# A change to a kernel

A Trainium2 kernel in raw Bass. Each change is traced through the code before it is run; then its result is given, and at the end why.

## The inputs

From the reference program:

~~~python
D_MODEL = 1024
BATCH = 1
SEQ = 256
DEPTH = 1
DEC_BATCH = 1
DEC_SEQ = 64
PAST_LEN = 128
CHUNK = 64
GLA_HEADS = 4
GLA_DK = D_MODEL // 2 // GLA_HEADS
GLA_DV = D_MODEL // GLA_HEADS
GLA_RANK = 16
GLA_GATE_NORM = 16.0
GLA_NORM_EPS = 1e-5
RWKV_HEAD = 64
RWKV_DIM = D_MODEL
RWKV_HEADS = RWKV_DIM // RWKV_HEAD
RWKV_W_RANK = 64
RWKV_A_RANK = 64
RWKV_G_RANK = 128
RWKV_GN_EPS = 64e-5
SSM_INNER = 2 * D_MODEL
SSM_HEADDIM = 64
SSM_HEADS = SSM_INNER // SSM_HEADDIM
SSM_GROUPS = 4
SSM_STATE = 128
SSM_CONV = 4
SSM_CONV_DIM = SSM_INNER + 2 * SSM_GROUPS * SSM_STATE
SSM_NORM_EPS = 1e-5
N_EXPERTS = 64
TOP_K = 8
N_EXPERT_GROUPS = 8
TOPK_GROUPS = 4
D_EXPERT = D_MODEL // 4
D_SHARED = D_EXPERT
ROUTED_SCALE = 2.5
MOE_BLOCK = 256
DN_ALPHA = (2.0 * DEPTH) ** 0.25
DN_BETA = (8.0 * DEPTH) ** -0.25
LN_EPS = 1e-5
N_GATE = 3 * D_MODEL
GLA_PROJ = 2 * GLA_HEADS * GLA_DK + 2 * GLA_HEADS * GLA_DV + GLA_RANK
SSM_PROJ = SSM_INNER + SSM_CONV_DIM + SSM_HEADS
~~~

The reference program's inputs, by name, type and shape:

~~~text
x_prompt: float32 [1, 256, 1024]
x_sample: float32 [1, 64, 1024]
state_gla: float32 [1, 1, 4, 128, 256]
state_rwkv: float32 [1, 1, 16, 64, 64]
state_rwkv_shift: float32 [1, 1, 1, 3328]
state_ssm: float32 [1, 1, 32, 64, 128]
state_ssm_conv: float32 [1, 1, 3, 3072]
ln_in_g: float32 [1024]
ln_in_b: float32 [1024]
w_in: float32 [1, 1024, 14640]
gla_wa2: float32 [1, 16, 512]
gla_ba: float32 [1, 512]
gla_norm_g: float32 [1, 256]
gla_wo: float32 [1, 1024, 1024]
rwkv_mu: float32 [1, 3328]
rwkv_w0: float32 [1, 1024]
rwkv_w2: float32 [1, 64, 1024]
rwkv_a0: float32 [1, 1024]
rwkv_a2: float32 [1, 64, 1024]
rwkv_g2: float32 [1, 128, 1024]
rwkv_k_k: float32 [1, 1024]
rwkv_k_a: float32 [1, 1024]
rwkv_r_k: float32 [1, 16, 64]
rwkv_ln_g: float32 [1, 1024]
rwkv_ln_b: float32 [1, 1024]
rwkv_wo: float32 [1, 1024, 1024]
ssm_conv_w: float32 [1, 4, 3072]
ssm_conv_b: float32 [1, 3072]
ssm_dt_bias: float32 [1, 32]
ssm_a_log: float32 [1, 32]
ssm_d: float32 [1, 32]
ssm_norm_g: float32 [1, 2048]
ssm_wo: float32 [1, 2048, 1024]
w_out: float32 [1, 1024, 1024]
ln1_g: float32 [1, 1024]
ln1_b: float32 [1, 1024]
w_router: float32 [1, 1024, 64]
router_bias: float32 [1, 64]
exp_w1: float32 [1, 64, 1024, 256]
exp_w3: float32 [1, 64, 1024, 256]
exp_w2: float32 [1, 64, 256, 1024]
sh_w1: float32 [1, 1024, 256]
sh_w3: float32 [1, 1024, 256]
sh_w2: float32 [1, 256, 1024]
ln2_g: float32 [1, 1024]
ln2_b: float32 [1, 1024]
~~~

## The kernel

This version passes the check below. Parts that the changes do not touch are left out, as marked.

~~~python
import concourse.bass as bass
from concourse import mybir
from contextlib import ExitStack
FP32 = mybir.dt.float32
I32 = mybir.dt.int32
ALU = mybir.AluOpType
ACT = mybir.ActivationFunctionType
AX = mybir.AxisListType
D = 1024
KT = D // 128
NTOK = 320
TT3 = 3
L = 64
NCH = NTOK // L
NPC = NCH - 1
HIST = 3
CW = HIST + L
# ... lines 18 to 20 left out
T_Z = 51
T_GLA = 67
T_GATE = 91
NT = 115
# ... lines 25 to 30 stand in the diff
N_RW = PRE + HEAD_R
N_S0 = N_RW + NCH * FILL
N_SSM = N_S0 + HEAD_S
N_G0 = N_SSM + NCH * FILL_S
N_GLA = N_G0 + HEAD_G
assert N_GLA + NPC * FILL_G == NT and N_S0 >= T_GLA and N_G0 >= T_GATE
V_MU, V_W0, V_A0, V_KK, V_KA, V_RK, V_LNG, V_LNB = 0, 26, 34, 42, 50, 58, 66, 74
V_BA, V_GNG, V_CW, V_CB, V_SNG, V_DSK, V_DTB, V_ALOG, V_TOK8 = 82, 86, 88, 184, 208, 224, 240, 241, 242
NV = 245
C_ID, C_ONE, C_BLK, C_M2, C_ML, C_E, C_RST, C_LH, C_PM, C_SEL, C_TRI, C_IOTA = (
    0, 128, 256, 384, 512, 576, 640, 1152, 1280, 1296, 1328, 1456)
NC = 1456 + NTOK
# ... lines 43 to 45 left out
NE, TOPK, NG, DE = 64, 8, 8, 256
CAP = 64
NP = NE // 2
SENT = NP - 2
NBLK = NTOK // CAP
FETCHED = (6, 11, 16, 21, 26)
SLOTS = NTOK * TOPK
MIX_ORDER = (0, 2, 3, 1)
STEP_ORDER = (0, 2, 1, 3)
MERGE_BANKS = ((0, 1, 2, 2), (3, 5, 4, 4))
def hybrid_layer(nc, io):
    ctx = ExitStack()
    with ctx:
        sems = {}
        def sem(name):
            if name not in sems:
                sems[name] = ctx.enter_context(nc.semaphore(name))
            return sems[name]
# ... lines 64 to 66 left out
        PS = ctx.enter_context(nc.psum_tensor("PS", [128, 8, 512], FP32))
        def sb(name, *shape):
            return ctx.enter_context(nc.sbuf_tensor(name, [128, *shape], FP32))
        CON = sb("constants", NC)
        VEC = sb("feature_vectors", NV)
        HISTS = sb("history", NT, 2, HIST)
        H0 = sb("h0", TT3, D)
        H0T = sb("h0T", KT, NTOK)
        REGION = sb("region", 53100 - (NC + NV + NT * 6 + TT3 * D + KT * NTOK))
# ... lines 76 to 78 left out
        at = [0]
# ... lines 80 to 89 left out
        def shaped(v, *shape):
            names = "abcd"[:len(shape)]
            if len(shape) <= 1:
                return v
            return v.rearrange(f"p ({' '.join(names)}) -> p {' '.join(names)}",
                               **{k: s for k, s in zip(names[1:], shape[1:])})
# ... lines 96 to 114 left out
        WR = take(RING, KT, 128)
        STG = take(RING, NCH, CW)
        OT = take(32, NTOK)
        mixer_base = at[0]
# ... lines 119 to 140 left out
        WSUM = [shaped(v, 4, KT // 2, 128) for v in (spare[:, 0:2048], tail)]
# ... lines 142 to 144 left out
        KH = KT // 2
        def quad_sum(b):
            return shaped(PS[:, b, 0:NTOK // 2], NCH, L // 2)
# ... lines 148 to 151 left out
        def pair_weights(p):
            return (EARLY, WR)[p // 2 % 2], 2 * (p % 2)
        def quad_out(i, j):
            return STG[:, i, :, HIST + 32 * j:HIST + 32 * j + 32]
        at[0] = mixer_base
# ... lines 157 to 160 left out
        T1, AB, LB, DT, AC, SELL = take(L), take(L), take(L), take(L), take(L), take(32)
# ... lines 162 to 165 left out
        assert at[0] <= REGION.shape[1], at[0]
        SUMS4 = [bank(0 if c == NPC else 3, 4, L, n=256) for c in range(NCH)]
        at[0] = mixer_base
        UG, UA, WA2 = take(24, L), take(L), take(512)
        T4, AB4, LB4, CS4, EG, EI, EE, QD, KI, KE, RG4 = (take(4, L) for _ in range(11))
        VT, KET, SCT, SG, O8, SQO, RR = take(4, 128), take(2, 128), take(2, L), take(4, 256), take(8, L), take(8, L), take(8, L)
# ... lines 172 to 177 stand in the diff
        W2 = [[v[:, 4096:6144] for v in pair] for pair in slot]
        ROWS = [shaped(REGION[:, (24576 if k < 3 else 0) + k % 3 * 4096:][:, 0:4096], 4, D) for k in range(6)]
# ... lines 180 to 189 stand in the diff
        assert at[0] <= REGION.shape[1], at[0]
        LN1 = Y
        LN2H = shaped(XE.rearrange("p a b -> p (a b)"), 2, 512)
        at[0] = 36864
        WRT, RB, SCO, CHO, TIE3 = take(KT, NE), take(NE), take(3, NE), take(3, NE), take(3, NE)
        SBI, CTOT = take(3, NE), take(NE)
        TOP, GSC, GM, CNT3 = take(3, NG, 8), take(3, 8), take(3, 8), take(3)
        assert at[0] <= 36864 + 768 + 1024
        HF = HISTS.rearrange("p a b c -> p (a b c)")
        TRK = shaped(HF[:, 0:192], 3, NE)
        HID, HIDT = HF[:, 0:256], shaped(HF[:, 256:512], 2, 128)
        HT = H0T.rearrange("p a b -> p (a b)")
# ... lines 202 to 207 stand in the diff
        IDX = ctx.enter_context(nc.sbuf_tensor("row_index", [128, 2], I32))
        FLAG = ctx.enter_context(nc.sbuf_tensor("overflow", [128, 1], I32))
        SKIP = 4096
        def sum_rows(e, k):
# ... lines 212 to 218 left out
                e.tensor_tensor(ACC[:, t, :], ACC[:, t, :], rw[:, 0], ALU.add)
            else:
                e.tensor_copy(ROWS[k][64:128, 0, 0:512], rw[:, 0, 512:D])
                e.drain()
# ... lines 223 to 229 stand in the diff
            e.wait_ge(sem("flag"), 1)
            return e.value_load(FLAG[0:1, 0:1], min_val=0, max_val=1)
        def rows_in_at(c):
            return c // 2 * 16 + (16 if c % 2 else 48)
        LNB = shaped(REGION[:, lnb_base:lnb_base + 2 * D], 2, D)
        BN = shaped(REGION[:, mixer_base + 2 * D:mixer_base + 2 * D + 36], 3, 2, 6)
        MV = shaped(REGION[:, mixer_base + 2 * D + 36:mixer_base + 2 * D + 42], 3, 2)
        RS = REGION[:, mixer_base + 2 * D + 42:mixer_base + 2 * D + 45]
        GBR = REGION[0:16, mixer_base + 2 * D + 48:mixer_base + 2 * D + 176]
        GB = REGION[:, mixer_base + 2 * D + 176:mixer_base + 2 * D + 192]
# ... lines 240 to 246 left out
        def _(sp):
            x = io['x'].rearrange("t p d -> p t d")
# ... lines 249 to 251 left out
            def weights(m, i, first=False):
                n = m * RING + i
                if not first:
                    sp.wait_ge(sem("tile_done"), n - RING + 1)
                sp.dma_start(WR[:, i, :, :], io['w_in'][n, :, :, :]).then_inc(sem(f"weights_in{i}"), 16)
            for i in range(RING):
                nc.sync.sem_inc(sem(f"weights_in{i}"), 48)
                weights(0, i, first=True)
            sp.dma_start(CON[:, 128:], io['consts'][:, 128:]).then_inc(sem("consts_in_or_rows_kept"), 16)
            sp.dma_start(VEC[:, :], io['vecs']).then_inc(sem("vectors_in"), 16)
            sp.dma_start(HISTS[:, :, :, :], io['hist']).then_inc(sem("vectors_in"), 16)
            def paired(p):
                ring, a = pair_weights(p)
                for k in range(2):
                    n = RING + 2 * p + k
                    if p > 1:
                        sp.wait_ge(sem("tile_done"), n - 2 * RING + 1)
                    landed = f"early_in_or_rows_in{a + k}" if ring is EARLY else f"weights_in{a + k}"
                    sp.dma_start(ring[:, a + k, :, :], io['w_in'][head_row(n), :, :, :]).then_inc(sem(landed), 16)
            for p in range(2):
                paired(p)
            for k in range(2):
                sp.dma_start(LNB[:, k, :], io['lnv'][k:k + 1, :].to_broadcast([128, D])).then_inc(sem("ln_in"), 16)
# ... lines 275 to 277 left out
            sp.dma_start(G2, io['small_w'][:, 2 * D:3 * D]).then_inc(sem("small_w_in"), 16)
            def paired_out(p):
                for n in (RING + 2 * p, RING + 2 * p + 1):
                    i = n % RING
                    if n < T_MISC:
                        sp.wait_ge(sem("tile_mixed"), n + 1)
                        sp.dma_start(ut[head_row(n), :, :, HIST:CW], CV[:, i]).then_inc(sem(f"store_done{i}"), 16)
                    elif n < T_XBC:
                        sp.wait_ge(sem("tile_moved"), n + 3)
                        sp.dma_start(ut[n, :, :, :], STG[:, i, :, :]).then_inc(sem(f"store_done{i}"), 16)
            def stored(e):
                for i in range(RING):
                    sp.wait_ge(sem(f"store_done{i}"), 16 * ((e - 1 - i) // RING + 2))
            def first_rows(a, e, landed):
                sp.dma_start(USS[:, 0, a:e], ut[a:e, :, 0, HIST:CW].rearrange("t p w -> p t w")).then_inc(sem(landed), 16)
# ... lines 293 to 313 left out
            def chunk_rows(c):
# ... lines 315 to 317 left out
                sp.dma_start(USS[:, c % 2], ut[0:26, :, c, HIST:CW].rearrange("t p w -> p t w")).then_inc(sem(f"rw_us{c % 2}"), 16)
# ... lines 319 to 321 left out
            def state_out(s):
                sp.wait_ge(sem("rw_state"), NPC + 1 + s)
                sp.dma_start(io['out_rwkv'][s], SS).then_inc(sem("state_out"), 16)
# ... lines 325 to 329 left out
            for s in range(2):
                sp.dma_start(io['out_shift'][s], SHO[:, s]).then_inc(sem("last_rows_out"), 16)
# ... lines 332 to 340 left out
            sp.dma_start(SS, io['st_rwkv']).then_inc(sem("state_in"), 16)
            fill_weights(NPC, range(RING, FILL))
            def conv_rows(c):
                if c > 0:
                    sp.wait_ge(sem("ss_bcs"), c + 1)
                sp.dma_start(XC, ut[T_XBC:T_XBC + 24, :, c, HIST:CW].rearrange("t p w -> p t w")).then_inc(sem("conv_in"), 16)
            def dt_rows(c):
                sp.wait_ge(sem("rows_free"), c + 1)
                sp.dma_start(UM, ut[T_MISC, :, c, HIST:CW]).then_inc(sem("rows_in"), 16)
# ... lines 350 to 358 left out
            for s in range(2):
                sp.dma_start(io['out_conv'][s], CVO[:, s]).then_inc(sem("last_rows_out"), 16)
# ... lines 361 to 363 left out
            for i in range(RING):
                sp.wait_ge(sem(f"store_done{i}"), 16 * (N_S0 // RING + 1))
            def z_rows(c):
                sp.wait_ge(sem("ss_z_free"), c + 1)
                sp.dma_start(UZ, ut[T_Z:T_Z + 16, :, c, HIST:CW].rearrange("t p w -> p t w")).then_inc(sem("ss_z_in"), 16)
# ... lines 369 to 378 left out
            sp.dma_start(io['out_ssm'][0], SN).then_inc(sem("state_out"), 16)
            sp.wait_ge(sem("state_out"), 48)
            sp.dma_start(SN, io['st_ssm']).then_inc(sem("state_in"), 16)
# ... lines 382 to 384 left out
            sp.dma_start(io['out_ssm'][1], SN).then_inc(sem("state_out"), 16)
            weights((N_GLA - 1) // RING, (N_GLA - 1) % RING)
            sp.wait_ge(sem("phase_over"), ENG * 3)
            sp.dma_start(WA2, io['small_w'][:, 3 * D:3 * D + 512]).then_inc(sem("small_w_in"), 16)
            for i in range(RING):
                sp.wait_ge(sem(f"store_done{i}"), 16 * ((T_GATE - 1 - i) // RING + 2))
            def gla(c):
                sp.wait_ge(sem("rows_free"), c + (NCH + 2))
                sp.dma_start(UA, ut[T_MISC, :, c, HIST:CW]).then_inc(sem("rows_in"), 16)
                sp.wait_ge(sem("gate_silu"), c + NCH)
                sp.dma_start(UG, ut[T_GLA:T_GLA + 24, :, c, HIST:CW].rearrange("t p w -> p t w")).then_inc(sem("rows_in"), 16)
                for f in range(FILL_G if c is not NPC else 0):
                    weights(c * (FILL_G // RING) + (N_GLA + f) // RING, (N_GLA + f) % RING)
            def gla_out(s):
                sp.wait_ge(sem("gl_state"), (NPC if s == 0 else NCH) + 1)
                sp.dma_start(io['out_gla'][s], SG).then_inc(sem("state_out"), 16)
                sp.wait_ge(sem("state_out"), 64 + 16 * (s + 1))
            for c in range(NPC):
                gla(c)
            gla(NPC)
# ... lines 405 to 412 stand in the diff
                mixer_weights(1, q, NT + 1 + k)
            for k in range(2):
                sp.dma_start(LN1[:, k, :], io['lnv'][2 + k:3 + k, :].to_broadcast([128, D])).then_inc(sem("ln_in"), 16)
            gla_out(1)
            sp.wait_ge(sem("phase_over"), ENG * 4)
            for i in range(RING):
                sp.wait_ge(sem(f"store_done{i}"), 16 * ((NT + RING - 1 - i) // RING + 1))
# ... lines 420 to 445 stand in the diff
            sp.dma_start(slot[1][1], io['moe_w'][NE, :, :]).then_inc(sem("x_rest_or_shared_in"), 16)
            def up_weights(e, r, i):
                sp.dma_start(W13[r][i], io['moe_w'][e, :, 0:4096]).then_inc(sem(f"weights_in{r}"), 16)
            def down_weights(e, r, i):
                sp.dma_start(W2[r][i], io['moe_w'][e, :, 4096:6144]).then_inc(sem(DOWN_IN[r]), 16)
# ... lines 451 to 470 left out
            for k in range(2):
                sp.dma_start(LN2[:, k, :], io['lnv'][4 + k:5 + k, :].to_broadcast([128, D])).then_inc(sem("ln_in"), 16)
            def rows_in(k):
# ... lines 474 to 478 left out
                sp.dma_start(ROWS[k][0:128 if k < 4 else 64], rows).then_inc(sem(f"early_in_or_rows_in{k}"), 16)
# ... lines 480 to 501 left out
            for k, t in enumerate((1, 0)):
                sp.wait_ge(sem("scaled"), k + 1)
                sp.dma_start(io['out_y'][t], ACC[:, t, :]).then_inc(sem("y_out"), 16)
            sp.wait_ge(sem("scaled"), TT3)
            for h in range(2):
                sp.dma_start(io['out_y'][2, 0:64, 512 * h:512 * h + 512], head(ACC, h)[:, 2, 0:512]).then_inc(sem("y_out"), 16)
            sp.wait_ge(sem("y_out"), 16 * (TT3 + 1))
        @block.tensor
        def _(pe):
            mm, turned = nc.tensor.matmul, nc.tensor.transpose
            def project_part(m, i, ks):
                n = m * RING + i
                if ks[0] == 0:
                    pe.wait_ge(sem(f"weights_in{i}"), (m + 1) * 16)
                    pe.wait_ge(sem("tile_moved"), RING + 2 if n in (PRE, PRE + 1) else n + 1)
                for k in ks:
                    last = mm(PS[:, 6 + i % 2, 0:NTOK], WR[:, i, k, :], H0T[:, k, :], start=(k == 0), stop=(k == KT - 1))
                if ks[-1] == KT - 1:
                    last.then_inc(sem("tile_done"), 1)
            def project(m, i):
                project_part(m, i, range(KT))
            def project_pair(m, p):
                pair = m * 4 + p
                u = p % 2
                ring, a = pair_weights(p)
                b = a + 1
                X, Z, W = (quad_sum(3 * u + x) for x in range(3))
                def product(out, lhs, rhs, start, freed=False):
                    for k in range(KH):
                        last = mm(out, lhs(k), rhs(k), start=start and k == 0, stop=k == KH - 1, skip_group_check=True)
                        if freed and k < 2:
                            last.then_inc(sem("tile_done"), 1)
                    last.then_inc(sem("quad"), 1)
                for i in (a, b):
                    if p < 2:
                        pe.wait_ge(sem(f"early_in_or_rows_in{i}"), m * 16 + 16)
                    else:
                        pe.wait_ge(sem(f"weights_in{i}"), m * 16 + 80)
                pe.wait_ge(sem("quads_out"), pair + 1)
                product(X, lambda k: ring[:, a, k, :], lambda k: H0H[:, k, 0], True)
                product(Z, lambda k: ring[:, b, KH + k, :], lambda k: TSUM[:, 3, k], True)
                pe.wait_ge(sem("weights_summed"), pair + 1)
                pe.wait_ge(sem("quad_kept"), pair * 4 + 1)
                product(X, lambda k: WSUM[u][:, 1, k], lambda k: TSUM[:, 1, k], False)
                pe.wait_ge(sem("quad_kept"), pair * 4 + 2)
                product(Z, lambda k: ring[:, a, KH + k, :], lambda k: H0H[:, KH + k, 0], True)
                product(W, lambda k: WSUM[u][:, 0, k], lambda k: TSUM[:, 0, k], True, True)
                pe.wait_ge(sem("quad_kept"), pair * 4 + 3)
                product(X, lambda k: WSUM[u][:, 2, k], lambda k: TSUM[:, 2, k], False)
                pe.wait_ge(sem("quad_kept"), pair * 4 + 4)
# ... lines 552 to 563 left out
            pe.wait_ge(sem("tile_moved"), 2)
# ... lines 565 to 575 left out
            for i in range(2):
                first_part(i, slice(128, NTOK)).then_inc(sem("tile_done"), 1)
            for i in range(2, RING):
                project(0, i)
            pe.wait_ge(sem("token_sums"), 1)
# ... lines 581 to 791 left out
            def gla(c):
# ... lines 793 to 809 left out
                if c is NPC:
                    pe.wait_ge(sem("tile_moved"), NT + 2)
# ... lines 812 to 848 left out
                if c is NPC:
                    pe.drain().then_inc(sem("phase_over"), 1)
                    merge_part(1, 0, 3)
                    merge_part(1, 2, 4)
            pe.wait_ge(sem("small_w_in"), 64)
            def merge_part(d, q, b):
                pe.wait_ge(sem(f"weights_in{q}"), d * 16 + 16 * ((NT + RING - 1 - q) // RING + 1))
                for k in range(KT):
                    last = mm(PS[:, b, 0:NTOK], WR[:, q, k, :], OT[:, 8 * q + k, :],
                              start=(k == 0 and q < 3), stop=(k == KT - 1 and q != 2))
                last.then_inc(sem("tile_done"), 1)
            for c in range(NPC):
# ... lines 861 to 883 stand in the diff
                              start=(k == 0), stop=(k == KT - 1))
            last.then_inc(sem("w_out_done"), 1)
            pe.wait_ge(sem("x_last_or_values_or_router_in"), 64)
            def w_out(t, h):
                for k in range(KT):
                    last = mm(PS[:, 2 * t + h, :], MG[:, k, t * 128:t * 128 + 128], WOUT[:, k, h * 512:h * 512 + 512],
# ... lines 890 to 896 left out
            def logits(t):
                pe.wait_ge(sem("h0T_ready"), EVICTED + TT3 - t)
                for k in range(KT):
                    for q in range(2 if t < 2 else 1):
                        o = t * 128 + 64 * q
                        last = mm(head(PS, q)[:, 2 * t, 0:NE], H0T[:, k, o:o + 64], WRT[:, k, :], start=(k == 0), stop=(k == KT - 1))
                last.then_inc(sem("logits"), 1)
            w13 = shaped(W13[1][1], KT, 512)
# ... lines 905 to 910 left out
            w_out(1, 1).then_inc(sem("w_out_done"), 1)
# ... lines 912 to 915 left out
            w_out(0, 1).then_inc(sem("w_out_done"), 1)
# ... lines 917 to 936 left out
            last.then_inc(sem("places"), 1)
# ... lines 938 to 980 left out
            def hidden(n, r, loads):
                pe.wait_ge(sem("x_left"), n + 2)
                pe.wait_ge(sem(f"weights_in{r}"), loads * 32 + 16 * mixer_loads(r))
# ... lines 984 to 1007 left out
            def combine(t, p, first=False, last=False):
                w = 128 if t < 2 else 64
                for h in range(2):
                    out = PS[:, back[t][h], :] if t < 2 else head(PS, h)[:, back[t][h], :]
                    done = mm(out, OH[:, p].rearrange("p a b -> p (a b)")[:, t * 128:t * 128 + w],
# ... lines 1013 to 1020 left out
            def fetched_half(n, h):
                if h == 0:
                    pe.wait_ge(sem("x_left"), n + 1)
                    pe.wait_ge(sem("fetched"), 16 * (FETCHED.index(n) + 1))
# ... lines 1025 to 1075 left out
        def _(act):
            def a_(out, in_, f, **kw):
                return nc.scalar.activation(out, in_, f, **kw)
# ... lines 1079 to 1096 left out
                    nc.scalar.sem_inc(sem("tile_moved"), 2)
# ... lines 1098 to 1103 left out
                act.wait_ge(sem("tile_done"), n + 1)
# ... lines 1105 to 1117 left out
                act.drain().then_inc(sem("tile_moved"), 1)
# ... lines 1119 to 1124 left out
                act.wait_ge(sem("tile_moved"), n + 3)
                act.dma_start(ut[n, :, :, :], STG[:, i, :, :]).then_inc(sem(f"store_done{i}"), 16)
            def keep(p, made, x, region):
                act.wait_ge(sem("quad"), 7 * p + made)
                a_(kept(p % 2, x), region, ACT.Copy)
                act.drain().then_inc(sem("quad_kept"), 1)
            def edges(n):
                i = n % RING
                act.wait_ge(sem(f"store_done{i}"), (n // RING + 1) * 16)
# ... lines 1134 to 1144 left out
            def paired_edges(p):
                act.wait_ge(sem("quads_out"), p + 3)
                for n in (RING + 2 * p, RING + 2 * p + 1):
                    edges(n)
                act.drain().then_inc(sem("tile_moved"), 2)
            for n in range(RING):
                move(n // RING, n % RING, False)
            for p in range(PAIRS):
                X, Z, W = (quad_sum(3 * (p % 2) + x) for x in range(3))
# ... lines 1154 to 1238 left out
            act.drain().then_inc(sem("gates_ready"), 1)
            nc.scalar.sem_inc(sem("ss_bcs"), 1)
# ... lines 1241 to 1286 left out
            def gla(c):
# ... lines 1288 to 1294 left out
                a_(VT, bank(1, 4, 128), ACT.Copy)
# ... lines 1296 to 1311 left out
                fill(3)
                root(RG4, "variance", NCH + one, "rstd")
            for c in range(NPC):
# ... lines 1315 to 1326 stand in the diff
                w = 128 if t < 2 else 64
                act.wait_ge(sem("h_turned"), 2 * TT3 - t)
                a_(H0T[:, :, t * 128:t * 128 + w], banks(2 * t, 2, KT, 128)[:, :, 0:w], ACT.Copy)
                act.drain().then_inc(sem("h0T_ready"), 1)
            def score(t):
                w = 128 if t < 2 else 64
                act.wait_ge(sem("logits"), TT3 - t)
                a_(SCO[0:w, t, :], PS[0:w, 2 * t, 0:NE], ACT.Sigmoid)
# ... lines 1335 to 1348 left out
            nc.scalar.sem_inc(sem("x_left"), 1)
# ... lines 1350 to 1391 left out
        def _(dve):
            def tt(out, a, b, op):
                return dve.tensor_tensor(out, a, b, op)
# ... lines 1395 to 1399 left out
            mul, add, sub, mx = ALU.mult, ALU.add, ALU.subtract, ALU.max
            def layer_norm(X, t, g, b, n_ln, BN=BN, MV=MV, RS=RS, w=128, eps=1e-5):
                X, BN, MV, RS, g, b = X[0:w], BN[0:w], MV[0:w], RS[0:w], g[0:w], b[0:w]
# ... lines 1403 to 1462 left out
            nc.vector.sem_inc(sem("token_sums"), 1)
# ... lines 1464 to 1466 left out
            nc.vector.sem_inc(sem("quads_out"), 2)
# ... lines 1468 to 1470 left out
                dve.wait_ge(sem("tile_moved"), n + 3)
# ... lines 1472 to 1475 left out
            def quads(p):
                u, a, b = p % 2, 2 * (p % 2), 2 * (p % 2) + 1
                X, Z, W = (quad_sum(3 * u + x) for x in range(3))
                dve.wait_ge(sem("quad"), 7 * p + 4)
                dve.wait_ge(sem("quad_kept"), 4 * p + 1)
                tt(quad_out(a, 0), kept(u, 0), Z, add)
                dve.wait_ge(sem("quad"), 7 * p + 6)
                dve.wait_ge(sem("quad_kept"), 4 * p + 4)
                for j in range(2):
                    tt(quad_out(b, j), kept(u, 2 + j), X, add)
                dve.wait_ge(sem("quad"), 7 * p + 7)
                tt(quad_out(a, 1), kept(u, 1), W, add)
                dve.drain().then_inc(sem("quads_out"), 1)
            def paired_shift(n):
                i, row = n % RING, head_row(n)
                dve.wait_ge(sem("tile_moved"), n + 3)
# ... lines 1492 to 1500 left out
            nc.vector.sem_inc(sem("rw_state"), 1)
# ... lines 1502 to 1509 left out
                dve.wait_ge(sem("tile_moved"), n + 3)
# ... lines 1511 to 1687 left out
            def neg_exp_a():
                dve.wait_ge(sem("gates_ready"), 1)
                ts(NA, NA, -1.0, None, mul)
            nc.vector.sem_inc(sem("ss_z_free"), 1)
# ... lines 1692 to 1715 left out
            def ssm(c):
# ... lines 1717 to 1752 left out
                nc.vector.sem_inc(sem("ss_z_free"), 1)
# ... lines 1754 to 1779 left out
            nc.vector.sem_inc(sem("rows_free"), 1)
            nc.vector.sem_inc(sem("gl_out"), 1)
            def gla(c):
# ... lines 1783 to 1805 left out
                nc.vector.sem_inc(sem("rows_free"), 1)
# ... lines 1807 to 1831 left out
                tt(OT[:, 8:16, bass.ds(c * L, L)], O8, RR, mul)
# ... lines 1833 to 1838 left out
            def merge(d, of, done):
                dve.wait_ge(sem("tile_done"), done)
                dve.wait_ge(sem("gates_ready"), d + 2)
                b = [PS[:, k, 0:NTOK] for k in of]
                tt(MG[:, d, :], b[0], GTF[:, d + 8, :], mul)
                tt(MTMP[:, 0], b[1], GTF[:, d, :], mul)
                tt(MTMP[:, 1], b[2], GTF[:, d + 16, :], mul)
                dve.drain()
                tt(MG[:, d, :], MG[:, d, :], MTMP[:, 0], add)
                dve.drain()
                tt(MG[:, d, :], MG[:, d, :], MTMP[:, 1], add)
# ... lines 1850 to 1859 stand in the diff
            def h1(t):
                dve.wait_ge(sem("w_out_done"), TT3 - t)
                if t == 2:
# ... lines 1863 to 1872 left out
                nc.vector.sem_inc(sem("h_ready"), 1)
            def wide(ap, n):
                return ap.to_broadcast([128, TT3, n])
            def choose(out, x, th, k, tie, rank, n):
# ... lines 1877 to 1879 left out
                dve.tensor_reduce(CNT3, out, AX.X, add)
                for t in range(TT3):
                    dve.tensor_tensor_scan(rank[:, t], tie[:, t], CON[:, C_ONE:C_ONE + n], 0.0, add, mul)
# ... lines 1883 to 1932 left out
            nc.vector.sem_inc(sem("shared_free"), 2)
# ... lines 1934 to 1942 left out
            dve.wait_ge(sem("places"), 1)
# ... lines 1944 to 1963 left out
            for t in range(2):
# ... lines 1965 to 1967 left out
                nc.vector.sem_inc(sem("shared_free"), 1)
# ... lines 1969 to 1973 left out
            nc.vector.sem_inc(sem("shared_free"), 1)
            nc.vector.sem_inc(sem("y_left"), 1)
            nc.vector.sem_inc(sem("y_right"), 1)
            nc.vector.sem_inc(sem("rows_out"), 2)
# ... lines 1978 to 2018 left out
                dve.drain().then_inc(sem("y_left"), 1)
            def turned_back(p):
                ts(OH[:, p].rearrange("p a b -> p (a b)")[:, 0:NTOK], CON[:, C_IOTA:C_IOTA + NTOK], TKI[:, p:p + 1],
# ... lines 2022 to 2028 stand in the diff
                for i in range(2):
                    e = 2 * FETCHED[0] + i
                    step = 2 * (FETCHED[1] - FETCHED[0])
# ... lines 2032 to 2039 left out
            for n in range(NP):
# ... lines 2041 to 2043 left out
                if n + 2 in FETCHED:
                    nc.vector.sem_inc(sem("onehot"), 1)
# ... lines 2046 to 2080 left out
            with dve.If(more > 0):
                dve.memset(ROWS[0][:, 0, :], 0.0)
                dve.drain().then_inc(sem("cleared"), 1)
                with dve.Fori(0, NP) as m:
                    for b in range(NBLK - 1):
                        n = m * (NBLK - 1) + (NP + b)
                        onehot(m, b % 2, b + 1)
                        x_step(n, b % 2, True, True)
# ... lines 2089 to 2095 stand in the diff
            dve.drain()
            dve.wait_ge(sem("ln_in"), 96)
            for t in range(TT3):
                dve.bn_aggr(MV2[:, t, :], BN2[:, t, :, :].rearrange("p a b -> p (a b)"))
# ... lines 2100 to 2104 left out
            for t in (1, 0, 2):
# ... lines 2106 to 2109 left out
                stt(x, x, MV2[:, t, 0:1], gb[:, 0, :], sub, mul)
# ... lines 2111 to 2116 left out
        def _(pool):
            ptt, mul, add, sub = pool.tensor_tensor, ALU.mult, ALU.add, ALU.subtract
            flat = lambda x: x.rearrange("p a b -> p (a b)")
            def weight_sums(p):
                u = p % 2
                ring, a = pair_weights(p)
                b = a + 1
                S1, S2, S3, S4 = (flat(WSUM[u][:, x]) for x in range(4))
                A11, A12, A21, A22 = (flat(ring[:, i, k * KH:k * KH + KH, :]) for i in (a, b) for k in range(2))
                for i in (a, b):
                    if ring is EARLY:
                        pool.wait_ge(sem(f"early_in_or_rows_in{i}"), p // 4 * 16 + 16)
                    else:
                        pool.wait_ge(sem(f"weights_in{i}"), p // 4 * 16 + 80)
                if p > 1:
                    pool.wait_ge(sem("quad"), 7 * p - 7)
# ... lines 2133 to 2138 left out
                pool.drain().then_inc(sem("weights_summed"), 1)
# ... lines 2140 to 2152 left out
            nc.gpsimd.sem_inc(sem("rows_free"), 1)
# ... lines 2154 to 2189 left out
            def store(n):
                if T_XBC <= n < T_XBC + 24:
                    pool.wait_ge(sem("tile_mixed"), n)
                    pool.dma_start(ut[n, :, :, HIST:CW], CV[:, n % RING]).then_inc(sem(f"conv_stored{n % RING}"), 16)
# ... lines 2194 to 2200 left out
            for c in range(NCH):
                pool.wait_ge(sem("ss_xs"), c + 1)
                if c > 0:
                    pool.wait_ge(sem("ss_yz"), c)
# ... lines 2205 to 2211 stand in the diff
                pool.wait_ge(sem("y_right"), n + 2)
                nc.gpsimd.sem_inc(sem("rows_taken"), 1)
                fetched = isinstance(n, int) and n in FETCHED
                places = IDXF[:, FETCHED.index(n):FETCHED.index(n) + 1] if fetched else IDX[:, p:p + 1]
                pool.indirect_dma_start(slots[:, :], bass.IndirectOffsetOnAxis(ap=places, axis=0),
# ... lines 2217 to 2219 left out
                nc.gpsimd.sem_inc(sem("rows_out"), 1)
# ... lines 2221 to 2228 left out
            for n in range(SENT):
                if n in (3, *FETCHED[:-1]):
                    fetch_rows((3, *FETCHED).index(n))
                scatter(n // 2, n % 2, n)
            more = overflowed(pool)
            with pool.If(more > 0):
                pool.wait_ge(sem("tokens"), TT3)
                nc.gpsimd.sem_inc(sem("rows_out"), 2)
# ... lines 2237 to 2267 left out
def _layout(i):
# ... lines 2269 to 2291 left out
    for at, name in ((V_MU, 'rwkv_mu'), (V_W0, 'rwkv_w0'), (V_A0, 'rwkv_a0'), (V_KK, 'rwkv_k_k'), (V_KA, 'rwkv_k_a'),
                     (V_RK, 'rwkv_r_k'), (V_LNG, 'rwkv_ln_g'), (V_LNB, 'rwkv_ln_b'), (V_BA, 'gla_ba'),
                     (V_GNG, 'gla_norm_g'), (V_CB, 'ssm_conv_b'), (V_SNG, 'ssm_norm_g')):
# ... lines 2295 to 2313 left out
    wo = np.zeros((8, 4, 128, 8, 128), f)
# ... lines 2315 to 2319 left out
    a['w_out'] = np.ascontiguousarray(_tiles(g['w_out'], D)[0])
# ... lines 2321 to 2342 left out
def kernel(**inputs):
# ... lines 2344 to 2349 left out
    io = {k: nc.dram_tensor(k, v.shape, _mybir.dt.from_np(v.dtype), kind="ExternalInput").ap() for k, v in a.items()}
    for n, s in _OUTS:
        io['out_' + n] = nc.dram_tensor('out_' + n, s, _mybir.dt.float32, kind="ExternalOutput").ap()
# ... lines 2353 to 2365 left out
~~~

## The check

Each version is built for the chip and then run in the instruction-level simulator with its race detector on. The run must end, and the outputs must be finite and agree with the reference within bounds. A version can fail by a data race, a semaphore race, a deadlock, NaN or inf, wrong values, a read of memory that it has not written, or a refusal by the build. The simulator fills memory that was never written with NaN and refuses most reads of bytes that still belong to an earlier tile.

## Change 1, to the kernel above

~~~diff
--- before.py
+++ after.py
@@ -25,6 +25,9 @@
 RING = 4
 PRE = 28
 PAIRS = (PRE - RING) // 2
+UNITS = 12
+UNIT_ORDER = (0, 2, 3, 1)
+GATE_OF = (8, 0, 16, 16)
 HEAD_R, FILL = 4, 8
 HEAD_S, FILL_S = 4, 4
 HEAD_G, FILL_G = 3, 4
@@ -172,6 +175,7 @@
         mixer_end = max(at[0], 24576)
         at[0] = mixer_base
         GT = take(24, NCH, L)
+        gates_end = at[0]
         GTF = GT.rearrange("p t c w -> p t (c w)")
         slot = [[REGION[:, (2 * r + i) * 6144:(2 * r + i) * 6144 + 6144] for i in range(2)] for r in range(3)]
         W13 = [[v[:, 0:4096] for v in pair] for pair in slot]
@@ -180,10 +184,12 @@
         assert mixer_base + 24 * NTOK <= mixer_end
         at[0] = mixer_end
         MG, MTMP, WOUT = take(8, NTOK), take(2, NTOK), take(KT, D)
+        wout_end = at[0]
         assert at[0] <= 36864
         at[0] = 36864
         OH, XE, Y, ACC = take(2, 3, 128), take(KT, 128), take(2, D), take(3, D)
         PLACE, INFO, SIL, GA = take(3, NE), take(3, 2 * NE), take(256), take(2)
+        acc_end = 36864 + 768 + KT * 128 + 2 * D + 3 * D + 3 * NE + 6 * NE + 256
         TKI, BN2, MV2, RS2 = take(2), take(3, 2, 6), take(3, 2), take(3)
         CNT, FLAGW = take(1), take(1)
         BN1, MV1, RS1 = BN2, MV2, RS2
@@ -202,6 +208,34 @@
         SHID, LN2 = shaped(HT[:, 0:2 * NTOK], 2, NTOK), shaped(HT[:, 0:2 * D], 2, D)
         XR, OHF = HT[:, 0:D], shaped(HT[:, 2 * D:2 * D + 384], 3, 128)
         INFOF = shaped(HT[:, 2 * D + 384:2 * D + 474], 3, len(FETCHED), 2, 3)
+        PIECE = 4 * 160
+        acc_base = 36864 + 768 + KT * 128 + 2 * D
+        assert acc_base + 6 * PIECE <= acc_end and RING * NCH * CW >= 2 * PIECE
+        STGF = STG.rearrange("p a b c -> p (a b c)")
+        places = {0: [REGION[:, acc_base + k * PIECE:][:, 0:PIECE] for k in range(3)],
+                  2: [REGION[:, acc_base + k * PIECE:][:, 0:PIECE] for k in range(3, 6)],
+                  3: [HT[:, k * PIECE:(k + 1) * PIECE] for k in range(3)],
+                  1: [HT[:, 3 * PIECE:4 * PIECE], STGF[:, 0:PIECE], STGF[:, PIECE:2 * PIECE]]}
+        OTS = {q: OT[:, 8 * q:8 * q + 8].rearrange("p k (h w) -> p k h w", h=2) for q in range(4)}
+        MSUM = {q: [shaped(places[q][0], KH, 160), shaped(places[q][1], KH, 160), OTS[q][:, 0:KH, 1],
+                    shaped(places[q][2], KH, 160)] for q in range(4)}
+        sum_at = ((gates_end, gates_end + 512, wout_end), (36864, 36864 + 512, 36864 + 1024))
+        assert gates_end + 1024 <= mixer_end and wout_end + 512 <= 36864 and 1536 <= 768 + KT * 128
+        USUM = [[shaped(REGION[:, o:o + 512], KH, 128) for o in offs] for offs in sum_at]
+        UKEPT = [HF[:, 0:640], MTMP.rearrange("p a b -> p (a b)")]
+        WOS = WOUT.rearrange("p a b -> p (a b)")[:, 0:4 * KT * 128].rearrange("p (r k f) -> p r k f", r=RING, k=KT)
+        def unit_weights(u):
+            if u in (0, 1, 4, 5):
+                return WOS, (2 * (u % 2), 2 * (u % 2) + 1), (u // 4 + PAIRS // 4 + 1) * 16
+            n = {2: 0, 3: 0, 6: 1, 7: 1, 8: 2, 9: 2, 10: 3, 11: 3}[u]
+            return WR, ((0, 2), (3, 1))[u % 2], n
+        def unit_in(u, i):
+            ring, _, n = unit_weights(u)
+            if ring is WOS:
+                return f"early_in_or_rows_in{i}", n
+            return f"weights_in{i}", 16 * ((NT + RING - 1 - i) // RING + 3 + n)
+        def unit_feature(u):
+            return 2 + u // 4 * 2, UNIT_ORDER[u % 4]
         GAF = ctx.enter_context(nc.sbuf_tensor("fetched_gates", [128, len(FETCHED)], FP32))
         IDXF = ctx.enter_context(nc.sbuf_tensor("fetched_places", [128, len(FETCHED)], I32))
         TOKF = ctx.enter_context(nc.sbuf_tensor("fetched_tokens", [128, len(FETCHED)], I32))
@@ -223,7 +257,7 @@
                 e.tensor_tensor(ACC[:, 2, 0:512], ACC[:, 2, 0:512], ROWS[k][:, 0, 0:512], ALU.add)
             return e.drain()
         def mixer_loads(q):
-            return (NT + RING - 1 - q) // RING + 8
+            return (NT + RING - 1 - q) // RING + 6
         DOWN_IN = ("weights_in3", "gates_in0", "gates_in1")
         DOWN_BASE = (16 * mixer_loads(3), 192, 192)
         def overflowed(e):
@@ -405,8 +439,16 @@
             def mixer_weights(d, q, done):
                 sp.wait_ge(sem("tile_done"), done)
                 sp.dma_start(WR[:, q, :, :], io['wo'][d, q, :, :, :]).then_inc(sem(f"weights_in{q}"), 16)
+            def load_unit(u, done):
+                d, q = unit_feature(u)
+                ring, slots_of, _ = unit_weights(u)
+                for k, i in enumerate(slots_of):
+                    sp.wait_ge(sem("tile_done"), done[k])
+                    sp.dma_start(ring[:, i, :, :], io['wo'][d + k, q, :, :, :]).then_inc(sem(unit_in(u, i)[0]), 16)
             for q in MIX_ORDER:
                 mixer_weights(0, q, NT)
+            for u in range(2):
+                load_unit(u, (NT, NT))
             gla_out(0)
             sp.dma_start(SG, io['st_gla']).then_inc(sem("state_in"), 16)
             for k, q in enumerate(MIX_ORDER[:3]):
@@ -420,26 +462,26 @@
             def gates(d, p):
                 for g in range(3):
                     sp.dma_start(GT[:, 8 * g + d, :, :], ut[T_GATE + 8 * g + d, :, :, HIST:CW]).then_inc(sem(f"gates_in{p}"), 16)
-            def merge_weights(d, of):
-                for q in of:
-                    k = STEP_ORDER.index(q)
-                    mixer_weights(d + (q != 1), q, d * 4 + (NT + k))
-            def merge_loads(d, p):
+            def freed(u):
+                return NT + 2 * RING + 2 * u + 2
+            gates(0, 0)
+            load_unit(2, (NT + 4, NT + 5))
+            gates(1, 1)
+            mixer_weights(1, 1, NT + 6)
+            for d in (2, 3):
                 sp.wait_ge(sem("gates_ready"), d)
-                gates(d, p)
-                merge_weights(d, STEP_ORDER)
-            gates(0, 0)
-            merge_weights(1, STEP_ORDER[:2])
-            gates(1, 1)
-            merge_weights(1, STEP_ORDER[2:])
-            sp.dma_start(WOUT, io['w_out']).then_inc(sem("w_out_in"), 16)
-            with sp.Fori(1, 3) as d2:
-                for p in range(2):
-                    merge_loads(d2 * 2 + p, p)
-            merge_loads(6, 0)
-            sp.wait_ge(sem("gates_ready"), 7)
-            gates(7, 1)
-            merge_weights(7, (1,))
+                gates(d, d % 2)
+            load_unit(3, (NT + 7, NT + 8))
+            for u in range(4, UNITS):
+                if u == 8:
+                    sp.wait_ge(sem("tile_done"), freed(5))
+                    sp.dma_start(WOUT, io['w_out']).then_inc(sem("w_out_in"), 16)
+                old = u - 4 if u < 8 else u - 2
+                load_unit(u, (freed(old), freed(old)))
+                if u < 8:
+                    sp.wait_ge(sem("gates_ready"), u)
+                    gates(u, u % 2)
+            sp.wait_ge(sem("tile_done"), freed(UNITS - 1))
             sp.dma_start(WRT, io['w_router']).then_inc(sem("x_last_or_values_or_router_in"), 16)
             sp.dma_start(RB, io['router_bias'].to_broadcast([128, NE])).then_inc(sem("x_last_or_values_or_router_in"), 16)
             sp.wait_ge(sem("merged"), 8)
@@ -861,23 +903,45 @@
                 gla(c)
             gla(NPC)
             pe.wait_ge(sem("phase_over"), ENG * 4)
-            def merge_step(d, p):
-                pe.wait_ge(sem("merged"), d)
-                for q in STEP_ORDER:
-                    merge_part(d + (q != 1), q, (MERGE_BANKS[p] if q == 1 else MERGE_BANKS[1 - p])[q])
+            def merge_unit(u):
+                p, q = PAIRS + u, UNIT_ORDER[u % 4]
+                ring, (a, b), _ = unit_weights(u)
+                X, Z, W = (PS[:, 3 * (u % 2) + x, 0:160] for x in range(3))
+                S1, S2, S4 = USUM[u % 2]
+                def product(out, lhs, rhs, start, freed=False):
+                    for k in range(KH):
+                        last = mm(out, lhs(k), rhs(k), start=start and k == 0, stop=k == KH - 1, skip_group_check=True)
+                        if freed and k < 2:
+                            last.then_inc(sem("tile_done"), 1)
+                    last.then_inc(sem("quad"), 1)
+                for i in (a, b):
+                    pe.wait_ge(sem(unit_in(u, i)[0]), unit_in(u, i)[1])
+                pe.wait_ge(sem("quads_out"), p + 1)
+                product(X, lambda k: ring[:, a, k, :], lambda k: OTS[q][:, k, 0], True)
+                product(Z, lambda k: ring[:, b, KH + k, :], lambda k: MSUM[q][3][:, k], True)
+                pe.wait_ge(sem("weights_summed"), p + 1)
+                pe.wait_ge(sem("quad_kept"), p * 4 + 1)
+                product(X, lambda k: S2[:, k], lambda k: MSUM[q][1][:, k], False)
+                pe.wait_ge(sem("quad_kept"), p * 4 + 2)
+                product(Z, lambda k: ring[:, a, KH + k, :], lambda k: OTS[q][:, KH + k, 0], True)
+                product(W, lambda k: S1[:, k], lambda k: MSUM[q][0][:, k], True)
+                pe.wait_ge(sem("quad_kept"), p * 4 + 3)
+                product(X, lambda k: ring[:, b, k, :], lambda k: MSUM[q][2][:, k], False, True)
+                pe.wait_ge(sem("quad_kept"), p * 4 + 4)
+                product(W, lambda k: S4[:, k], lambda k: OTS[q][:, KH + k, 1], False)
             merge_part(0, 1, 1)
             merge_part(1, 3, 4)
-            for q in STEP_ORDER:
-                merge_part(1 + (q != 1), q, MERGE_BANKS[q == 1][q])
-            with pe.Fori(1, 3) as d2:
-                for p in range(2):
-                    merge_step(d2 * 2 + p, p)
-            merge_step(6, 0)
-            merge_part(7, 1, MERGE_BANKS[1][1])
-            pe.wait_ge(sem("merged"), 7)
+            merge_part(1, 1, 5)
+            pe.wait_ge(sem("merged"), 1)
+            pe.wait_ge(sem("token_sums"), 2)
+            merge_unit(0)
+            pe.wait_ge(sem("merged"), 2)
+            pe.wait_ge(sem("token_sums"), 3)
+            for u in range(1, UNITS):
+                merge_unit(u)
             pe.wait_ge(sem("w_out_in"), 16)
             for k in range(KT):
-                if k == KT - 1:
+                if k == KT - 2:
                     pe.wait_ge(sem("merged"), 8)
                 for h in range(2):
                     last = mm(head(PS, h)[:, 6 + h, :], MG[:, k, 256:NTOK], WOUT[:, k, h * 512:h * 512 + 512],
@@ -1315,12 +1379,27 @@
                 gla(c)
             gla(NPC)
             meet(act, 4)
-            with act.Fori(0, 4) as d2:
-                for p in range(2):
-                    act.wait_ge(sem(f"gates_in{p}"), d2 * 48 + 48)
-                    g = GTF.rearrange("p (g d) w -> p g d w", g=3)[:, :, d2 * 2 + p, :]
-                    a_(g, g, ACT.Sigmoid)
-                    act.drain().then_inc(sem("gates_ready"), 1)
+            def open_gates(d):
+                act.wait_ge(sem(f"gates_in{d % 2}"), d // 2 * 48 + 48)
+                g = GTF.rearrange("p (g d) w -> p g d w", g=3)[:, :, d, :]
+                a_(g, g, ACT.Sigmoid)
+                act.drain().then_inc(sem("gates_ready"), 1)
+            def keep_unit(u, made, x, region):
+                act.wait_ge(sem("quad"), 7 * (PAIRS + u) + made)
+                a_(UKEPT[u % 2][:, 160 * x:160 * x + 160], region, ACT.Copy)
+                act.drain().then_inc(sem("quad_kept"), 1)
+            for d in range(4):
+                open_gates(d)
+            act.wait_ge(sem("merged"), 2)
+            for u in range(UNITS):
+                X, Z, W = (PS[:, 3 * (u % 2) + x, 0:160] for x in range(3))
+                act.wait_ge(sem("quads_out"), PAIRS + u + 1)
+                keep_unit(u, 1, 0, X)
+                keep_unit(u, 2, 2, Z)
+                keep_unit(u, 3, 1, X)
+                keep_unit(u, 5, 3, W)
+                if 1 <= u <= 4:
+                    open_gates(u + 3)
             def h1_root(t):
                 root(RS1[:, t:t + 1], "ln_var", 2 * TT3 - t, "ln_rstd")
             def h1_turned(t):
@@ -1850,10 +1929,37 @@
                 dve.drain().then_inc(sem("merged"), 1)
             dve.tensor_copy(H0[64:128, 2, 512:D], H0[0:64, 2, 512:D])
             merge(0, (6, 1, 7), NT + 6)
-            with dve.Fori(0, 3) as d2:
-                for p in range(2):
-                    merge(d2 * 2 + (p + 1), MERGE_BANKS[1 - p], d2 * 8 + (4 * p + NT + 10))
-            merge(7, MERGE_BANKS[1], NT + 32)
+            merge(1, MERGE_BANKS[1], NT + 8)
+            def unit_out(u):
+                p, (d, q) = PAIRS + u, unit_feature(u)
+                X, Z, W = (PS[:, 3 * (u % 2) + x, 0:160] for x in range(3))
+                K = UKEPT[u % 2]
+                part = lambda x: K[:, 160 * x:160 * x + 160]
+                dve.wait_ge(sem("quad"), 7 * p + 4)
+                dve.wait_ge(sem("quad_kept"), 4 * p + 1)
+                tt(part(0), part(0), Z, add)
+                dve.wait_ge(sem("quad"), 7 * p + 6)
+                dve.wait_ge(sem("quad_kept"), 4 * p + 4)
+                for x in (2, 3):
+                    tt(part(x), part(x), X, add)
+                dve.wait_ge(sem("quad"), 7 * p + 7)
+                tt(part(1), part(1), W, add)
+                dve.drain()
+                dve.wait_ge(sem("gates_ready"), d + 3)
+                gate = GTF[:, d + GATE_OF[q]:d + GATE_OF[q] + 2, :].rearrange("p a b -> p (a b)")
+                out = MG[:, d:d + 2, :].rearrange("p a b -> p (a b)")
+                if q == UNIT_ORDER[0]:
+                    tt(out, K, gate, mul)
+                    dve.drain().then_inc(sem("quads_out"), 1)
+                    return
+                tt(K, K, gate, mul)
+                dve.drain()
+                tt(out, out, K, add)
+                dve.drain().then_inc(sem("quads_out"), 1)
+                if q == UNIT_ORDER[3]:
+                    nc.vector.sem_inc(sem("merged"), 2)
+            for u in range(UNITS):
+                unit_out(u)
             dve.wait_ge(sem("ln_in"), 64)
             dve.memset(SCO, 0.0)
             dve.drain().then_inc(sem("score_room_or_fetch_onehot"), 1)
@@ -2022,7 +2128,7 @@
                    None, ALU.is_equal)
                 dve.drain().then_inc(sem("turned_back"), 1)
             def add_rows(k):
-                dve.wait_ge(sem(f"early_in_or_rows_in{k}"), 64)
+                dve.wait_ge(sem(f"early_in_or_rows_in{k}"), 96)
                 sum_rows(dve, k)
             onehot(1, 1, 0)
             for t in range(TT3):
@@ -2089,7 +2195,7 @@
                         hid_step(n)
                         y_step(n, b % 2)
                 for k in range(6):
-                    dve.wait_ge(sem(f"early_in_or_rows_in{k}"), 80 if k < 4 else 16)
+                    dve.wait_ge(sem(f"early_in_or_rows_in{k}"), 112 if k < 4 else 16)
                     sum_rows(dve, k)
                 for t in range(TT3):
                     stats(t)
@@ -2205,7 +2311,50 @@
                 pool.tensor_tensor(XD, XS_, vec(V_DSK, 16, L), ALU.mult)
                 pool.drain().then_inc(sem("ss_xd"), 1)
             meet(pool, 3)
+            halves = lambda x: x.rearrange("p k w -> p (k w)")
+            def token_sums(q):
+                B11, B12, B21, B22 = (OTS[q][:, k * KH:k * KH + KH, h] for k in range(2) for h in range(2))
+                T1, T2, _, T4 = MSUM[q]
+                ptt(T1, B12, B11, sub)
+                pool.drain()
+                ptt(T2, B22, T1, sub)
+                pool.drain()
+                ptt(T4, B21, T2, sub)
+                pool.drain()
+            def token_sum_in_place(q, done):
+                pool.wait_ge(sem("tile_done"), done)
+                ptt(MSUM[q][2], OTS[q][:, KH:, 1], MSUM[q][2], sub)
+                pool.drain()
+            def unit_sums(u):
+                p = PAIRS + u
+                ring, (a, b), _ = unit_weights(u)
+                A11, A12, A21, A22 = (ring[:, i, k * KH:k * KH + KH, :] for i in (a, b) for k in range(2))
+                S1, S2, S4 = USUM[u % 2]
+                for i in (a, b):
+                    pool.wait_ge(sem(unit_in(u, i)[0]), unit_in(u, i)[1])
+                if u > 1:
+                    pool.wait_ge(sem("quad"), 7 * p - 7)
+                ptt(S1, A21, A22, add)
+                pool.drain()
+                ptt(A21, A11, A21, sub)
+                ptt(S2, S1, A11, sub)
+                pool.drain()
+                ptt(S4, A12, S2, sub)
+                pool.drain().then_inc(sem("weights_summed"), 1)
+            for q in (0, 2):
+                token_sums(q)
             meet(pool, 4)
+            unit_sums(0)
+            token_sum_in_place(0, NT + 4)
+            nc.gpsimd.sem_inc(sem("token_sums"), 1)
+            unit_sums(1)
+            for q, done in ((2, NT + 5), (3, NT + 7), (1, NT + 8)):
+                if q != 2:
+                    token_sums(q)
+                token_sum_in_place(q, done)
+                nc.gpsimd.sem_inc(sem("token_sums"), 1)
+            for u in range(2, UNITS):
+                unit_sums(u)
             last_slot = pool.to_reg(SLOTS - 1)
             def scatter(m, p, n):
                 pool.wait_ge(sem("y_left"), n + 2)
~~~

### Trace

1. Hunks in order.
 - Constants: `UNITS`, `UNIT_ORDER`, `GATE_OF`.
 - Markers `gates_end`, `wout_end`, `acc_end`.
 - Views: `places`, `OTS`, `MSUM` (in ACC, H0T, STG), `USUM`, `UKEPT` (history, `MTMP`), `WOS` (inside WOUT).
 - `mixer_loads` goes from +8 to +6.
 - SP: `load_unit`, new gate and weight order.
 - PE: `merge_unit`, banks 0-5, `tile_done`, `quad`.
 - ACT: `open_gates`, `keep_unit`.
 - DVE: `unit_out`.
 - Row counts 64 to 96 and 80 to 112.
 - Pool: `token_sums`, `token_sum_in_place`, `unit_sums`.

2. Space. `acc_base` = 36864+768+1024+2048 = 40704. Six pieces of 640 are 3840, against 3072+192+384+256+192-192 = 3904 (ACC 3072, PLACE 192, INFO 384, SIL 256). They fit. STG holds 4*5*67 = 1340, at least 1280. The history holds 115*6 = 690, at least 640. H0T holds 2560 = 4*640. WOUT ends at 24576+3200+8192 = 35968 when `mixer_end` is 24576, and 35968+512 = 36480 is below 36864. Closed, with asserts for the rest.

3. Is the algebra right? S1=A21+A22, S3=A11-A21 in place, S2=S1-A11, S4=A12-S2. T1=B12-B11, T2=B22-T1, T4=B21-T2, and T3=B22-B12 in place over B12. Bank X holds A11·B11, kept as part 0. Z=A22·T4 is kept as part 2. X+=S2·T2 is kept as part 1. Z=A12·B21 is added to part 0. W=S1·T1 is kept as part 3. X+=S3·T3 is added to parts 2 and 3. W+=S4·B22 is added to part 1. These are the four blocks C11, C12, C21, C22, and 4*160 matches `MG[:, d:d+2, :]`. The values are right if the ordering is.

4. Semaphore counts. `early_in_or_rows_in{i}`: 3 earlier loads, then 64 for units 0/1 and 80 for 4/5; one row load gives 96 and the next 112. Agrees. `weights_in`: tiles+2 after d=1, then +3+n with n=0..3, so tiles+6 = `mixer_loads`. Agrees. `merged`: 2 plus 3*2 = 8, met before k=6 by `if k == KT - 2`. `tile_done`: merge parts up to NT+8, then two per unit, so `freed(0)` = NT+10 and `freed(11)` = NT+32. Agrees as totals.

5. Can ACT, DVE and SP block each other? `gates_ready` starts at 1. DVE unit 0 has d=2 and waits for 5, met by the four opened before the loop. Unit 4 waits for 7, met after units 1 and 2. SP issues gates 4 after `load_unit(4, ...)`, which needs only `freed(0)`. ACT opens gate 4 after its part of unit 1, so units 0 and 1 finish without it. No cycle. `quads_out` starts at 2, so unit u waits for unit u-2, which protects banks 3*(u%2) and `UKEPT`. Unit 1's banks 3-5 are free after `merged` 2. Closed.

6. Are weight slots reloaded only after their last read? Unit 0 uses `WOS` slots a=0, b=1. Its releasing product is `product(X, lambda k: ring[:, b, k, :], lambda k: MSUM[q][2][:, k], False, True)`. With `freed` set, `if freed and k < 2: last.then_inc(sem("tile_done"), 1)` fires at k=0 and k=1. KH is 4, so k=2 and k=3 still read `ring[:, 1, 2]` and `ring[:, 1, 3]`. `tile_done` is NT+10 when k=1 completes.
 SP's `load_unit(4, (freed(0), freed(0)))` waits for exactly NT+10 and issues DMAs into slots 0 and then 1. No further wait stands between them. In `project_pair` the released product was `product(W, lambda k: WSUM[u][:, 0, k], ...)`, which reads no ring slot, so all ring reads came before its increments. Here the released product reads the ring itself.
 The increment on k=1 says nothing about the later k=2 and k=3, since an increment attached to an engine instruction reports that instruction's completion (the Trainium skill, PSUM page). The DMA write of slot 1 is unordered with two matmul reads.

7. The same at other trips. Unit 5's `freed(5)` = NT+20 admits `sp.dma_start(WOUT, ...)`, which covers `WOS` slot 3, while k=2,3 of unit 5 may still read it. Unit 6's `freed(6)` = NT+22 admits unit 8 into WR slot 2, again b. After unit 11, WRT and RB cover 36864 to 37440, on `USUM[1]` S1 and part of S2, whose products precede the increment; S4 at 37888 is untouched. That last one closes.

8. Are token sums ready when PE reads them? `token_sums` starts at 1. Pool makes it 2 after q=0, 3 after q=2, 4 after q=3, 5 after q=1. PE waits for 2 before unit 0 and 3 before unit 1, and never for 4. Unit 2 has q=3. Its second product reads `MSUM[q][3][:, k]`, the T4 piece in H0T, before `pe.wait_ge(sem("weights_summed"), p + 1)`.
 Earlier waits: unit 1's `weights_summed` at PAIRS+2 comes from `unit_sums(1)`, which Pool runs before `token_sums(3)`. `unit_in(2, i)` depends on SP loads after NT+4 and NT+5, and `quads_out` PAIRS+3 on unit 0 at DVE. None follows Pool's write of T4 for q=3. So PE may read old H0T bytes there: a second unordered pair. Unit 3's Z follows unit 2's `weights_summed`, which comes after every token sum, so it closes.

9. In-place T3: q=0 waits NT+4, q=2 NT+5, q=3 NT+7, q=1 NT+8, matching the merge parts that read the whole OT before. Closed. `token_sums(1)` writes STG after NT+7, while only SP is seen to wait for the last `store_done`; the ACT and `meet` lines that might order it are left out, so no finding rests on this.

10. Weighing. Steps 6 and 8 each give an access pair in SBUF with no ordering path. The pair of unit 2's Z against Pool's T4 write comes about as early as unit 0's slot reload; both are data races, present by construction on every schedule. The arithmetic and counts are otherwise consistent, so no hang is expected before. The forecast is a data race reported on the weight slot or the token sum; a pass would need a detector that judges only by actual timing.

Verdict before the run: it fails with a data race (chance of passing: 6 in 100).

### Result

The version failed with a data race.

~~~text
RaceCondition: Single-core race (core 0)
WRITE(region) without proper synchronization with prior op READ(region) that updates store_done0 to 480, but this WRITE only waited on store_done0 >= 464. The prior op is SDMA packets on HWDGE queue of Activation (qActDynamicHW) engines 0,1,2,3,4,5,6,7,8,9,10,11,12,13,14,15 (#63 on engine 0).
Prior Instruction I-10419 : ACT DMACopy wait:S[tile_moved]>=115 out=[dt.float32@projected_set+4802560:[[335, 128], [1, 335]]] in=[dt.float32@region_set+4096:[[44757, 128], [1, 335]]] queue=qActDynamicHW mode=Copy oob_is_err=True cce_op=AluOpType.bypass single_packet=False ant_dge_precooked=True  update:S[store_done0]+=16
Current Instruction I-14460 :  PL TensorTensor out=[dt.float32@region_set+4096:[[44757, 128], [1, 640]]] in=[dt.float32@region_set+9436:[[44757, 128], [320, 4], [1, 160]], dt.float32@h0T_set+1920:[[2560, 128], [1, 640]]] op=AluOpType.subtract 
~~~

## Trying a fix

The prior operation is Activation's DMA out of `STG[:, 0]` at region offset 4096; its wait `tile_moved` >= 115 is `n + 3`, so n is 112. It raises `store_done0` to 480. The current Pool subtract is `ptt(T2, B22, T1, sub)` of `token_sums(1)`, writing 640 elements at 4096, because `places[1]` puts two pieces in `STGF`. Pool is covered only to 464; `tile_done` and `meet` do not supply the last store. Pool must wait for the final count of all four slots, as SP already does, before that call. Step 9 left this open. Steps 6 and 8 hold too: the slot release precedes two reads of slot b, so it moves to the last W product, which reads no ring, and PE needs `token_sums` 4 before unit 2.

~~~diff
--- before.py
+++ after.py
@@ -927,7 +927,7 @@
                 product(W, lambda k: S1[:, k], lambda k: MSUM[q][0][:, k], True)
                 pe.wait_ge(sem("quad_kept"), p * 4 + 3)
-                product(X, lambda k: ring[:, b, k, :], lambda k: MSUM[q][2][:, k], False, True)
+                product(X, lambda k: ring[:, b, k, :], lambda k: MSUM[q][2][:, k], False)
                 pe.wait_ge(sem("quad_kept"), p * 4 + 4)
-                product(W, lambda k: S4[:, k], lambda k: OTS[q][:, KH + k, 1], False)
+                product(W, lambda k: S4[:, k], lambda k: OTS[q][:, KH + k, 1], False, True)
             merge_part(0, 1, 1)
             merge_part(1, 3, 4)
@@ -939,4 +939,6 @@
             pe.wait_ge(sem("token_sums"), 3)
             for u in range(1, UNITS):
+                if u == 2:
+                    pe.wait_ge(sem("token_sums"), 4)
                 merge_unit(u)
             pe.wait_ge(sem("w_out_in"), 16)
@@ -2350,4 +2352,7 @@
             unit_sums(1)
             for q, done in ((2, NT + 5), (3, NT + 7), (1, NT + 8)):
+                if q == 1:
+                    for i in range(RING):
+                        pool.wait_ge(sem(f"store_done{i}"), 16 * ((NT + RING - 1 - i) // RING + 1))
                 if q != 2:
                     token_sums(q)
~~~

The store counts become 480, 480, 480 and 464, the final ones, so no uncounted increment follows. Each unit still adds two to `tile_done`, now after every ring read, and WRT and RB do not reach S4 at 37888. PE's new wait needs only `tile_done` NT+7, which earlier merge parts supply, so no cycle appears. The remaining risk is an overlap of the new buffers with a left-out view or a late reader, which the first race stopped the run from showing. Chance of passing: 80 in 100.

The patched version passed the check.

The passing run bears out the Pool wait for the reported pair. It does not prove the moved release or the added `token_sums` wait, which no run tested alone, and the patched version was not run on a chip. The patch cures the fault; reloads may start only in each unit's last product. "needs only `tile_done` NT+7" is false: Pool also finishes `unit_sums(1)` first, which waits for unit 1's weight loads.

## Why change 1 failed

The rule is the Trainium skill's, on its DMA page: an intermediate count does not show that a DMA's data has moved, the full completion increment does, so a compute engine's write over the source is safe once it is ordered after that count; here Pool's write is not ordered after it. SP's wait does not reach Pool. The `meet` lines are left out, so that `meet` does not carry the last store to Pool is read from the message's 464. Before the change, no printed Pool line wrote `STG` in this phase, and `edges` waits for a slot's earlier store.

On hardware the values could go wrong: a late store would send sums to `ut` row 112, a gate row, which is read back later. Not run.

The trace in hindsight. The verdict was right, but the reported race was reached through another pair than those of steps 6 and 8. Step 9 named the site, "`token_sums(1)` writes STG after NT+7, while only SP is seen to wait", then rested no finding on it because the `meet` lines are left out. Step 10 is false in "a data race reported on the weight slot or the token sum" if taken as the pairs of steps 6 and 8.

Steps 6 and 8 recount correctly (NT+10, with k=2 and 3 still reading the slot; unit 2 has q=3), but no run shows their races. The patched version orders both pairs and the reported one together.

To carry over. When a change reuses a staging buffer as scratch, check that the new write is ordered after the reads of every DMA that may still be reading the bytes it overwrites, here by the writer's own engine waiting for the full count on each slot's own semaphore; a wait on another queue helps only if something carries it over.
